# A change to a kernel

A Trainium2 kernel in Tile. Each change is traced through the code before it is run; then its result is given, and at the end why.

## The inputs

From the reference program:

~~~python
D_MODEL = 1024
BATCH = 1
SEQ = 512
DEPTH = 1
SB_HEADS = 8
SB_HEAD_DIM = 64
SB_WIDTH = SB_HEADS * SB_HEAD_DIM
Q_BLOCK = 128
CONV_GROUPS = 8
CONV_GROUP_DIM = 64
CONV_WIDTH = CONV_GROUPS * CONV_GROUP_DIM
CONV_KSIZE = 3
N_BRANCHES = 2
N_GROUPS = 4
EXPERTS_PER_GROUP = 8
N_EXPERTS = N_GROUPS * EXPERTS_PER_GROUP
TOP_K_IN_GROUP = 2
D_EXPERT = 256
NORM_EPS = 1e-6
IN_SIZES = (SB_WIDTH, SB_WIDTH, SB_WIDTH, CONV_WIDTH, CONV_WIDTH, CONV_WIDTH, D_MODEL, D_MODEL)
IN_PROJ_WIDTH = sum(IN_SIZES)
IN_SPLITS = tuple(int(s) for s in np.cumsum(IN_SIZES)[:-1])
GRID_W = 64
CTX_LEN = 256
EPS = 1e-6
N_HEADS = 8
N_KV_HEADS = 2
HEAD_DIM = 64
AXIS_ROPE_DIM = HEAD_DIM // 2
ROPE_THETA = 10000.0
HY_DIM = D_MODEL // 2
HY_ORDER = 2
HY_SHORT = 3
HY_EMB_BANDS = 16
HY_EMB_DIM = 1 + 2 * HY_EMB_BANDS
HY_FFN = 64
HY_FAST_DECAY = 0.3
HY_SLOW_DECAY = 1.5
HY_TARGET = 1e-2
Q_DIM = N_HEADS * HEAD_DIM
KV_DIM = N_KV_HEADS * HEAD_DIM
HY_COLS = (HY_ORDER + 1) * HY_DIM
def setup_inputs(seed=0):
    out = dict(first_inputs(seed))
    for name, value in second_inputs(seed + 1).items():
        if name != "x":
            out[name + "_2"] = value
    return out
def setup_inputs(seed=0):
    import zlib
    import numpy as np
    out = dict(_drawn_inputs(seed))
    spreads = {}
    factors = {'k_norm_g': 3.023,
     'b_router_group': 3.774,
     'b_router_expert': 2.779,
     'ctx_2': 3.385,
     'ada_b_2': 2.683,
     'norm_mix_g_2': 6.455,
     'norm_ffn_g_2': 28.336,
     'q_norm_g_2': 36.821,
     'k_norm_g_2': 38.227,
     'hy_conv_b_2': 6.514,
     'hf_b1_2': 7.449,
     'hf_b2_2': 6.213,
     'hf_b3_2': 4.853,
     'hf_freq_2': 8.0,
     'final_norm_g_2': 7.887}
    for name, (base, spread) in spreads.items():
        noise = np.random.default_rng([zlib.crc32(name.encode()), seed]).standard_normal(out[name].shape)
        drawn = base * np.exp(spread * noise) if base else spread * noise
        out[name] = __import__('jax').numpy.asarray(drawn.astype(out[name].dtype))
    for name, factor in factors.items():
        out[name] = (out[name] * factor).astype(out[name].dtype)
    return out
~~~

## The kernel

This version passes the check below. Parts that the changes do not touch are left out, as marked.

~~~python
import math
from contextlib import ExitStack
import numpy as np
import concourse.bass as bass
import concourse.tile as tile
from concourse import mybir
from concourse.masks import make_identity
F32 = mybir.dt.float32
F32R = mybir.dt.float32r
BF = mybir.dt.bfloat16
F16 = mybir.dt.float16
I32 = mybir.dt.int32
# ... lines 13 to 18 left out
D = 1024
# ... lines 20 to 34 left out
class Emit:
# ... lines 36 to 39 left out
    def dma(self, out, in_):
        return self.nc.sync.dma_start(out=out, in_=in_)
# ... lines 42 to 47 left out
    def split(self, hi, lo, src, eng=None):
        nc = self.nc
        nc.scalar.activation(hi, src, AF.Copy)
        (eng or nc.vector).tensor_tensor(lo, src, f32(hi), op=ALU.subtract)
    def wload(self, ap, pool=None, eng=None):
        w = (pool or self.wraw).tile([128, 1024], F32, name="wraw")
# ... lines 54 to 58 left out
        hi = self.whi.tile([128, 1024], F32R, name="whi")
        lo = self.wlo.tile([128, 1024], F32R, name="wlo")
        self.split(hi[:, :n], lo[:, :n], v, eng)
        return hi, lo
# ... lines 63 to 70 left out
        return self.ps2.tile([128, 512], F32, name="acc")
# ... lines 72 to 94 left out
    def x_tile(self):
        xp = self.xes.enter_context(self.tc.tile_pool(name="xp", bufs=1, side="right"))
        self.x = xp.tile([128, NT, D], F32, name="x_tok")
    def setup(self, es):
# ... lines 99 to 101 left out
        self.ps2 = es.enter_context(tc.tile_pool(name="ps2", bufs=2, space=PSUM))
        self.wraw = es.enter_context(tc.tile_pool(name="wraw", bufs=4))
        self.whi = es.enter_context(tc.tile_pool(name="whi", bufs=3))
        self.wlo = es.enter_context(tc.tile_pool(name="wlo", bufs=3))
# ... lines 106 to 158 left out
    def block1(self, es0):
# ... lines 160 to 163 left out
        with ExitStack() as es:
# ... lines 165 to 169 left out
            with ExitStack() as e2:
                at = e2.enter_context(tc.tile_pool(name="at", bufs=2))
# ... lines 172 to 182 left out
                def v_prep(c):
                    r = at.tile([128, 1280], F32, name="sg") if c < 2 else at.tile([128, 1284], F32, name="sn", bufs=SNB)
                    self.dma(r[:, :D], A["xT"][c])
                    raws.append(r)
                    for kk in range(2):
                        k = 2 * c + kk
                        h = r[:, kk * S:kk * S + S]
                        nc.scalar.activation(xh[:, k], h, AF.Copy, scale=gx[k])
                        nc.vector.scalar_tensor_tensor(xl[:, k], h, gx[k], f32(xh[:, k]), op0=ALU.mult, op1=ALU.subtract)
                    vw.append(self.wload(A["w1v"][c]))
# ... lines 193 to 226 left out
                em.close()
# ... lines 228 to 231 left out
                for t in range(NT):
                    p3 = pv[t].rearrange("p (h d) -> p h d", h=8)
                    nc.scalar.activation(vhl[:, t, :, 0:64], p3, AF.Copy, scale=rstd[:, t:t + 1])
                    nc.vector.scalar_tensor_tensor(vhl[:, t, :, 64:128], p3, rstd[:, t:t + 1], f32(vhl[:, t, :, 0:64]),
                                                   op0=ALU.mult, op1=ALU.subtract)
                nc.scalar.activation(vf, pv[0].rearrange("p (h d) -> p h d", h=8), AF.Copy, scale=rstd[:, 0:1])
# ... lines 238 to 244 left out
                def conv_tile(j):
# ... lines 246 to 255 left out
                    nc.scalar.activation(y, cu[:, :S], AF.Copy, scale=w[2])
# ... lines 257 to 273 left out
                def attn_head(p, par, qk):
# ... lines 275 to 292 left out
                    nc.scalar.activation(f[:, :1280], pz[:, :1280], AF.Sigmoid, scale=-1.0)
# ... lines 294 to 335 left out
                    of = at.tile([128, S], F32, name="of")
# ... lines 337 to 346 left out
            fill = Fill(self.ada(self.mes.enter_context(tc.tile_pool(name="ap", bufs=2, side="right"))))
            mg = self.mes.enter_context(tc.tile_pool(name="mg", bufs=1, side="right"))
            mh = mg.tile([128, KD, S], F32R, name="mh")
            ml = mg.tile([128, KD, S], F32R, name="ml")
            with ExitStack() as e2:
                self.banks(e2, 6)
                m2 = e2.enter_context(tc.tile_pool(name="mg2", bufs=2))
                for m in range(KD):
                    g = []
                    for i in range(2):
# ... lines 357 to 359 left out
                        g.append(s)
# ... lines 361 to 371 left out
    def out_proj(self, wd, mh, ml, tiles, gate=None, pool=None, fill=None):
# ... lines 373 to 393 left out
    def out_proj_tiles(self, wd, mh, ml, gate, pool, wpool):
# ... lines 395 to 411 left out
        for c in range(4):
            if c < 2:
                r = self.wraw.tile([128, 1024], F32, name="wraw")
# ... lines 415 to 419 left out
            ws.append(w)
# ... lines 421 to 428 left out
    def moe(self, fill):
# ... lines 430 to 436 left out
        with ExitStack() as es:
# ... lines 438 to 465 left out
            with ExitStack() as e2:
                r2 = e2.enter_context(tc.tile_pool(name="r2", bufs=2))
                mh, ml, ada = self.merged
                gb = r2.tile([128, D], F32, name="gb", bufs=1)
                self.dma(gb, A["g_ffn1"].to_broadcast([128, D]))
# ... lines 471 to 480 left out
                self.mes.close()
# ... lines 482 to 486 left out
                def row(t):
                    h2[t] = r2.tile([128, D], F32, name="h2", bufs=3)
                    stt(h2[t], self.x[:, t], rs[t // m][:, t % m:t % m + 1], gb, op0=ALU.mult, op1=ALU.mult)
                    self.store(h2d[t * 128:(t + 1) * 128, :], h2[t])
                def logits(t):
                    hT = []
                    for kk in range(2):
# ... lines 494 to 497 left out
                        hT.append(r2.tile([128, 512], F32, name="h2T", bufs=3))
# ... lines 499 to 621 left out
            def eload(ap):
                ne[0] += 1
                w = (we if ne[0] % 4 else self.wraw).tile([128, 1024], F32, name="wraw")
# ... lines 625 to 672 left out
            gw = T([NT], "gw")
            red(gw, ex, axis=AX.X, op=ALU.add)
            nc.vector.reciprocal(gw, gw)
# ... lines 676 to 681 left out
            tt(wt[:, 0], s2, gw, op=ALU.mult)
# ... lines 683 to 726 left out
            gs = [[eload(yt[t, c]) for c in range(2)] for t in range(NT)]
            ac, ve = nc.scalar.activation, nc.vector
            self.pes = ExitStack()
            self.xn = self.pes.enter_context(tc.tile_pool(name="xnp", bufs=1, side="right")).tile([128, NT, D], F32, name="xn4")
# ... lines 731 to 735 left out
            def add(t, c):
                stt(self.x[:, t], gs[t][c], wt[:, c, t:t + 1], self.x[:, t], op0=ALU.mult, op1=ALU.add)
# ... lines 738 to 761 left out
            ac(self.xn[:, 0], self.x[:, 0], AF.Copy, scale=ra[:, 0:1])
            ts(self.xn[:, 1], self.x[:, 1], ra[:, 1:2], None, op0=ALU.mult)
            next(B_), next(B_)
            ac(self.xn[:, 2], self.x[:, 2], AF.Copy, scale=ra[:, 2:3])
            rb = next(B_)
            ts(self.xn[:, 3], self.x[:, 3], rb, None, op0=ALU.mult)
    def ada(self, wpool):
# ... lines 769 to 775 left out
        for n in range(12):
# ... lines 777 to 781 left out
            for c in range(4):
                w = wpool.tile([128, 1024], F32, name="aw", bufs=3)
                self.dma(w, A["wada"][4 * n + c])
                for kk in range(2):
                    k = 2 * c + kk
                    for i in who:
# ... lines 788 to 793 left out
                        elif k == ADAP[0]:
                            nc.scalar.activation(acp[i], v, AF.Copy, scale=s_)
                        else:
                            t = wpool.tile([128, 512], F32, name="adt", bufs=1)
                            nc.scalar.activation(t, v, AF.Copy, scale=s_)
# ... lines 799 to 815 left out
    def modulated_T(self, xs, n, rstd, a, b, hh, hl, pool):
        nc = self.nc
        xn = pool.tile([128, n, D], F32, name="xn")
        for t in range(n):
            nc.scalar.activation(xn[:, t], xs(t), AF.Copy, scale=rstd[t])
        for k in range(KD):
# ... lines 822 to 825 left out
            if n == 4 and k % 2:
                nc.scalar.activation(f, p[:, :128 * n], AF.Identity, scale=a[:, k:k + 1], bias=b[:, k:k + 1])
# ... lines 828 to 831 left out
    def modulated_tile(self, t, rstd, a, b, hh, hl, pool, xn):
        nc = self.nc
        c = slice(t * 128, t * 128 + 128)
        nc.scalar.activation(xn, self.x[:, t], AF.Copy, scale=rstd)
        for kk in range(0, KD, 4):
            p = self.bank()
            f = pool.tile([128, 512], F32, name="hf", bufs=2)
            for k in range(4):
                o = slice(k * 128, k * 128 + 128)
                nc.tensor.transpose(p[:, o], xn[:, (kk + k) * 128:(kk + k) * 128 + 128], self.ident)
                if k % 2:
                    nc.scalar.activation(f[:, o], p[:, o], AF.Identity, scale=a[:, kk + k:kk + k + 1],
# ... lines 844 to 881 left out
    def dft_consts(self, pool, n):
        w = self.wraw.tile([128, 1024], F32, name="wraw")
# ... lines 884 to 905 left out
    def fold(self, sm, df, lo, up, i, eng=None):
        if i == 0:
            (eng or self.nc.vector).tensor_tensor(sm, lo, up, op=ALU.add)
            (eng or self.nc.vector).tensor_tensor(df, lo, up, op=ALU.subtract)
        else:
            stt = self.nc.vector.scalar_tensor_tensor
            stt(sm, lo, self.notlast[:, 0:1], up, op0=ALU.mult, op1=ALU.add)
            stt(df, up, self.notlast[:, 1:2], lo, op0=ALU.mult, op1=ALU.add)
# ... lines 914 to 927 left out
    def load_decay(self):
        n = self.ndecay = getattr(self, "ndecay", -1) + 1
        if n < 8:
            d = self.fpool.tile([128, 512], F32, name="fdec", bufs=2)
            self.dma(d, self.A["decay"][:, 2 * (n % 2) + n // 2 % 2])
            self.decays.append(d)
# ... lines 934 to 952 left out
    def filters(self, pool, psum):
# ... lines 954 to 962 left out
        for o in range(2):
# ... lines 964 to 967 left out
            for i in range(2):
                d = []
                for u in range(2):
# ... lines 971 to 1000 left out
                    d.append((sm, d1))
                    yield
                for j in range(2):
                    lo, up = d[0][j], d[1][j]
                    ab, ab2 = t512("fab"), t512("fab2")
                    self.fold(ab, ab2, lo, up, i)
# ... lines 1007 to 1037 left out
    def fillers(self):
# ... lines 1039 to 1043 left out
        self.filter_loads(fl.enter_context(tc.tile_pool(name="fl", bufs=1, side="right")))
        with ExitStack() as es:
            pool = es.enter_context(tc.tile_pool(name="fc", bufs=1, side="right"))
            yield from self.context(pool)
        with fl, ExitStack() as es:
            pool = es.enter_context(tc.tile_pool(name="ff", bufs=1, side="right"))
            psum = es.enter_context(tc.tile_pool(name="ffp", bufs=1, space=PSUM, side="right"))
            yield from self.filters(pool, psum)
    def block2(self, es0):
# ... lines 1053 to 1056 left out
        with ExitStack() as es:
# ... lines 1058 to 1069 left out
            with ExitStack() as e2:
# ... lines 1071 to 1073 left out
                def value(k):
# ... lines 1075 to 1079 left out
                    if k % 2:
                        nc.scalar.activation(f, p, AF.Identity, scale=sc, bias=bi)
                    else:
                        nc.scalar.activation(hh[:, k], p, AF.Identity, scale=sc, bias=bi)
# ... lines 1084 to 1093 left out
            self.man.close()
            self.pes.close()
            xd = tc.dram_tile([S, D], F32, name="xd2")
            self.store(xd.rearrange("(t p) d -> p t d", p=128), self.x)
            self.xes.close()
            with ExitStack() as e2:
                self.banks(e2, 6)
                ph = e2.enter_context(tc.tile_pool(name="hy", bufs=1))
                pw = e2.enter_context(tc.tile_pool(name="hyw", bufs=2))
# ... lines 1103 to 1108 left out
                for e in range(2):
                    w = self.wraw.tile([128, 1024], F32, name="wraw")
                    self.dma(w, A["dft"][e])
                    self.split(dh[:, e], dl[:, e], w, nc.gpsimd)
                for g in range(3):
                    ts_ = []
                    for j in range(4):
# ... lines 1116 to 1119 left out
                        nc.scalar.activation(o, p, AF.Identity, scale=w[1], bias=w[3])
                        stt(o[:, 0:S - 1], p[:, 1:S], w[0], o[:, 0:S - 1], op0=ALU.mult, op1=ALU.add)
                        stt(o[:, 1:S], p[:, 0:S - 1], w[2], o[:, 1:S], op0=ALU.mult, op1=ALU.add)
                        if g < 2:
                            f = pw.tile([128, S], F32, name="zf", bufs=4)
                            ts_.append(f)
# ... lines 1126 to 1145 left out
                for o in range(2):
# ... lines 1147 to 1172 left out
                    gs = [self.wload(A["idft"][c], eng=nc.gpsimd) for c in range(2)]
                    if o == 0:
                        for i in range(2):
                            P, Q = self.bank(), self.bank()
                            for p, (gh, gl), rows in ((P, gs[0], shared), (Q, gs[1], differ)):
                                for n, k in enumerate(rows):
# ... lines 1179 to 1189 left out
                            lo = pw.tile([128, S], F32, name="y2")
                            up = pw.tile([128, S], F32, name="y1")
                            if i == 0:
                                tt(lo, ps, Q, op=ALU.add)
                                tt(up, ps, Q, op=ALU.subtract)
                            else:
                                stt(lo, ps, self.notlast[:, 0:1], Q, op0=ALU.mult, op1=ALU.add)
                                stt(up, Q, self.notlast[:, 1:2], ps, op0=ALU.mult, op1=ALU.add)
                            tt(lo, lo, x1[:, 2 + i], op=ALU.mult)
                            tt(up, up, x1[:, i], op=ALU.mult)
                            sm = pw.tile([128, S], F32, name="y1")
                            df = pw.tile([128, S], F32, name="y2")
                            self.fold(sm, df, lo, up, i)
                            self.split(vhl[:, 0, i], vhl[:, 1, i], sm)
                            self.split(vhl[:, 0, 2 + i], vhl[:, 1, 2 + i], df)
                    else:
                        po = [self.bank() for _ in range(4)]
                        for c, rows in enumerate((shared, differ)):
                            gh, gl = gs[c]
                            for j in range(4):
                                p = po[j][:, c * 256:c * 256 + 256]
                                r = slice(j * 128, j * 128 + 128)
                                for n, k in enumerate(rows):
# ... lines 1213 to 1236 left out
            with ExitStack() as e2:
                at = e2.enter_context(tc.tile_pool(name="at2", bufs=2))
# ... lines 1239 to 1263 left out
                def q_prep(p_):
# ... lines 1265 to 1268 left out
                    for par in range(2):
# ... lines 1270 to 1272 left out
                        res.append(qs)
# ... lines 1274 to 1316 left out
                def values(h, pr, sm):
# ... lines 1318 to 1328 left out
                    if h % 2 == 0:
                        of.append(at.tile([128, S], F32, name="of2"))
# ... lines 1331 to 1341 left out
                for h in range(8):
                    cur = nxt
                    if h % 2 == 0 and h < 6:
                        nq.append(q_prep(h // 2 + 1))
# ... lines 1346 to 1353 left out
            mg = self.mes.enter_context(tc.tile_pool(name="mg2_", bufs=1, side="right"))
# ... lines 1355 to 1373 left out
                self.merged = mh, ml, g1, mg
    def top16(self, pool, src, n, vals, idx):
        nc = self.nc
        nc.vector.max(vals[:, 0:8], src)
        nc.vector.max_index(idx[:, 0:8], vals[:, 0:8], src)
        w = pool.tile([128, n], F32, name=f"mr{n}")
        nc.vector.match_replace(w, vals[:, 0:8], src, -3.0e38)
        nc.vector.max(vals[:, 8:16], w)
        nc.vector.max_index(idx[:, 8:16], vals[:, 8:16], w)
    def peer(self):
        tc, nc, A = self.tc, self.nc, self.A
        mm = nc.tensor.matmul
        tt, ts, stt = nc.vector.tensor_tensor, nc.vector.tensor_scalar, nc.vector.scalar_tensor_tensor
        red = nc.vector.tensor_reduce
        ND = NT - 1
        TD = 128 * ND
        gd = [tc.dram_tile([ND - 1, 128, 32, 128], F32, name=f"gd{j}") for j in range(4)]
        ad = tc.dram_tile([AHEAD, 128, TD], F32, name="ad")
        xd = tc.dram_tile([S, D], F32, name="xd")
        with ExitStack() as es:
            pp = es.enter_context(tc.tile_pool(name="pp", bufs=1))
            hh = pp.tile([128, KD, S], F32R, name="hph")
            hl = pp.tile([128, KD, S], F32R, name="hpl")
            ht = pp.tile([128, D], F32, name="htok")
            gg = pp.tile([128, 128], F32, name="gg")
            ei = pp.tile([128, 128], I32, name="ei")
            at = pp.tile([128, 128], F32, name="at")
            wt = pp.tile([128, 128], F32, name="wt")
            gy = pp.tile([128, D], F32, name="gy")
            g2 = pp.tile([128, D], F32, name="fg2")
            self.dma(g2, self.mod[0:1, 5 * D:6 * D].to_broadcast([128, D]))
            dn = es.enter_context(tc.tile_pool(name="dn", bufs=2))
            eb = es.enter_context(ExitStack())
            self.banks(eb, 6)
            a, b = self.pa, self.pb
            def u_chunk(c, eng=None):
                wh, wl = self.wload(A["puT"][c], eng=eng)
                p = self.acc()
                for k in range(KD):
                    s_ = slice(k * 128, k * 128 + 128)
                    self.mm3(p[:, :TD], wh[:, s_], wl[:, s_], hh[:, k, :TD], hl[:, k, :TD], k == 0, k == KD - 1)
                g = dn.tile([128, TD], F32, name="ga", bufs=4)
                nc.scalar.activation(g, p[:, :TD], AF.Gelu_apprx_tanh)
                if c < AHEAD:
                    self.dma(ad[c], g)
                    return None
                return g
            def ahead(n, eng=nc.gpsimd):
                for _ in range(n):
                    if nu[0] < AHEAD:
                        u_chunk(nu[0], eng)
                        nu[0] += 1
            nu = [0]
            with ExitStack() as e2s:
                pm = e2s.enter_context(tc.tile_pool(name="pm", bufs=1))
                mh, ml, g1, mg = self.merged
                r1 = pm.tile([128, D], F32, name="r1")
                r2 = pm.tile([128, D], F32, name="r2")
                self.dma(r1, self.mod[0:1, 4 * D:5 * D].to_broadcast([128, D]))
                self.dma(r2, A["g_ffn2"].to_broadcast([128, D]))
                stt(r1, r1, 1.0, r2, op0=ALU.add, op1=ALU.mult)
                self.dma(r2, self.mod[0:1, 3 * D:4 * D].to_broadcast([128, D]))
                proj = self.out_proj_tiles(A["w2o"], mh, ml, g1, mg, pm)
                next(proj)
                for t in range(NT):
                    next(proj, None)
                    xn = pm.tile([128, D], F32, name="xn", bufs=2)
                    ssq = self.small.tile([128, 1], F32, name="ssq1")
                    nc.scalar.activation(xn, self.x[:, t], AF.Square, accum_out=ssq)
                    rstd = self.row_rstd(ssq, 1, "rr1")
                    self.modulated_tile(t, rstd, a, b, hh, hl, pm, xn)
                    if t == ND - 1:
                        ahead(4, None)
                tt(ht, xn, r1, op=ALU.mult)
                tt(ht, ht, r2, op=ALU.add)
            self.store(xd.rearrange("(t p) d -> p t d", p=128), self.x)
            self.mes.close()
            self.xes.close()
            ga = es.enter_context(tc.tile_pool(name="gat", bufs=4, side="right"))
            er = es.enter_context(ExitStack())
# ... lines 1454 to 1460 stand in the diff
                    if i == 256:
                        return
                    ng[0] += 1
                    s = i % 128
                    if i == 128:
                        use(0)
# ... lines 1467 to 1473 stand in the diff
                    use(lag)
            def use(lag):
                while len(rows) > lag:
                    i, r = rows.pop(0)
                    s = i % 128
                    if i < GPOOL:
                        nc.gpsimd.tensor_tensor(r, r, ht, op=ALU.mult)
                        nc.scalar.activation(r, r, AF.Copy, accum_out=at[:, s:s + 1])
                    elif i < 128:
                        stt(r, r, 1.0, ht, op0=ALU.mult, op1=ALU.mult, accum_out=at[:, s:s + 1])
                    elif s == 0:
                        ts(gy, r, wt[:, 0:1], None, op0=ALU.mult)
                    else:
                        stt(gy, r, wt[:, s:s + 1], gy, op0=ALU.mult, op1=ALU.add)
            with ExitStack() as ek:
                pv = ek.enter_context(tc.tile_pool(name="pval", bufs=1))
                slot = pv.tile([128, 3, ND, 128], F32, name="slot")
                i16 = pv.tile([128, 2, 16], F16, name="i16")
                for half in range(2):
                    nc.gpsimd.iota(i16[:, half], pattern=[[1 + 3 * half, 16]], base=0, channel_multiplier=0,
                                   allow_small_or_imprecise_dtypes=True)
                pk = ek.enter_context(tc.tile_pool(name="pk", bufs=2))
                def scores(h):
                    val = pk.tile([128, NT, 2, 16], F32, name="tkv", bufs=3)
                    ixu = pk.tile([128, NT, 2, 16], U32, name="tki", bufs=3)
                    keys = pk.tile([128, 256], F32, name="keys")
                    self.dma(keys, A["pkeys"][h])
                    for half in range(2):
                        wh, wl = self.wload(A["pwq"][2 * h + half], eng=nc.gpsimd if h >= 0 else None)
                        ps = self.acc()
                        for k in range(KD):
                            c = slice(k * 128, k * 128 + 128)
                            self.mm3(ps, wh[:, c], wl[:, c], hh[:, k], hl[:, k], k == 0, k == KD - 1)
                        q = pk.tile([128, S], F32, name="pq")
                        nc.scalar.activation(q, ps, AF.Copy)
                        p3 = self.bank()
                        for t in range(NT):
                            c = slice(t * 128, t * 128 + 128)
                            mm(p3[:, c], lhsT=q[:, c], rhs=keys[:, half * 128:half * 128 + 128], start=True, stop=True)
                        sk = pk.tile([128, NT, 128], F32, name="sk")
                        nc.scalar.activation(sk, p3.rearrange("p (t n) -> p t n", t=NT), AF.Copy)
                        for t in range(NT):
                            self.top16(pk, sk[:, t], 128, val[:, t, half], ixu[:, t, half])
                        ahead(1)
                    return val, ixu
                def best16(h, val, ixu):
                    cand = pk.tile([128, NT, 80], F32, name="cand")
                    for o, i0, ni, nj in BLOCKS:
                        nc.gpsimd.tensor_tensor(
                            cand[:, :, o:o + ni * nj].rearrange("p t (i j) -> p t i j", i=ni),
                            val[:, :, 0, i0:i0 + ni, None].to_broadcast([128, NT, ni, nj]),
                            val[:, :, 1, None, 0:nj].to_broadcast([128, NT, ni, nj]), op=ALU.add)
                    best = pk.tile([128, NT, 16], F32, name="best")
                    pos = pk.tile([128, NT, 16], U32, name="pos")
                    for t in range(NT):
                        self.top16(pk, cand[:, t], 80, best[:, t], pos[:, t])
                    ahead(h % 2)
                    g = pk.tile([128, NT, 16], F32, name="gslot")
                    mx = pk.tile([128, NT], F32, name="bmx")
                    nm = pk.tile([128, NT], F32, name="bnm")
                    nc.scalar.activation(nm, best[:, :, 0], AF.Copy, scale=-1.0)
                    for t in range(NT):
                        nc.scalar.activation(g[:, t], best[:, t], AF.Exp, bias=nm[:, t:t + 1],
                                             accum_out=mx[:, t:t + 1])
                    nc.vector.reciprocal(mx, mx)
                    hs = slice(h * 16, h * 16 + 16)
                    tt(slot[:, 2, :, hs], g[:, :ND], mx[:, :ND, None].to_broadcast([128, ND, 16]), op=ALU.mult)
                    tt(gg[:, hs], g[:, ND], mx[:, ND:NT].to_broadcast([128, 16]), op=ALU.mult)
                    kf = pk.tile([128, NT, 2, 16], F16, name="kfl")
                    nc.scalar.activation(kf, ixu, AF.Copy)
                    u = [pk.tile([128, NT, 16], U32, name=f"pu{i}", bufs=1) for i in range(3)]
                    ts(u[0], pos, 2, 0x3c, op0=ALU.logical_shift_left, op1=ALU.bitwise_and)
                    ts(u[0], u[0], 0x40, None, op0=ALU.bitwise_or)
                    ts(u[1], pos, 4, 7, op0=ALU.logical_shift_right, op1=ALU.bitwise_xor)
                    tt(u[2], u[0], u[1], op=ALU.logical_shift_right)
                    tt(u[1], u[2], u[1], op=ALU.logical_shift_left)
                    tt(u[0], u[0], u[1], op=ALU.bitwise_xor)
                    ts(u[0], u[0], 0x3c, None, op0=ALU.bitwise_and)
                    e = pk.tile([128, 2, NT, 16], F32, name="e12")
                    for half in range(2):
                        pu = pk.tile([128, NT * 16, 2], F16, name=f"pu2{half}")
                        nc.scalar.activation(pu, (u[0] if half else u[2]).rearrange("p t k -> p (t k)")[:, :, None]
                                             .to_broadcast([128, NT * 16, 2]), AF.Copy)
                        eq = pk.tile([128, NT * 16, 16], F16, name="eq", bufs=2)
                        tt(eq.rearrange("p n (i j) -> p n i j", j=2), pu[:, :, None].to_broadcast([128, NT * 16, 8, 2]),
                           i16[:, half].rearrange("p (i j) -> p i j", j=2)[:, None].to_broadcast([128, NT * 16, 8, 2]),
                           op=ALU.is_equal)
                        eq4 = eq.rearrange("p (t k) i -> p t k i", t=NT)
                        tt(eq4, eq4, kf[:, :, half, None, :].to_broadcast([128, NT, 16, 16]), op=ALU.mult)
                        for n in (8, 4):
                            tt(eq[:, :, 0:n], eq[:, :, 0:n], eq[:, :, n:2 * n], op=ALU.add)
                        red(e[:, half].rearrange("p t k -> p (t k)"), eq[:, :, 0:4], axis=AX.X, op=ALU.add)
                    nc.scalar.activation(slot[:, 0:2, :, hs], e[:, :, :ND], AF.Copy)
                    ef = pk.tile([128, 16], F32, name="ef")
                    stt(ef, e[:, 0, ND], 128.0, e[:, 1, ND], op0=ALU.mult, op1=ALU.add)
                    nc.scalar.activation(ei[:, hs], ef, AF.Copy)
                cur = scores(0)
                for h in range(8):
                    nxt = scores(h + 1) if h < 7 else None
                    if h == 7:
                        ahead(TRANS)
                    best16(h, *cur)
                    if h:
                        gather(2)
                    cur = nxt
                for t in range(ND):
                    c = slice(t * 32, t * 32 + 32)
                    p = self.bank()
                    for j in range(3):
                        nc.tensor.transpose(p[:, j * 128:j * 128 + 128], slot[:, j, t], self.ident)
                    v = [p[:, j * 128:j * 128 + 128].rearrange("p (q n) -> p q n", n=4) for j in range(3)]
                    for i in range(2):
                        for j in range(2):
                            nc.scalar.activation(eT[:, c, j, :, i], v[j], AF.Copy)
                        nc.scalar.activation(eT[:, c, 2, :, i], v[2], AF.Copy, scale=WSCALE)
                    for i in range(2):
# ... lines 1590 to 1596 stand in the diff
                i1 = spare[:, 0:128]
                nc.gpsimd.iota(i1, pattern=[[1, 128]], base=0, channel_multiplier=0,
                               allow_small_or_imprecise_dtypes=True)
                ih = spare[:, 128:192].bitcast(F16).rearrange("p (a b) -> p a b", b=2)
                nc.vector.tensor_copy(spare[:, 128:192].bitcast(F16), i1)
                nu0, ng0 = nu[0], ng[0]
                for t in range(ND):
                    for q in range(32):
                        e = eT[:, t * 32 + q].rearrange("p j n i -> p (j n) i")
                        o = p2.tile([128, 8, 64, 2], F16, name="oh", bufs=3)
                        tt(o, ih[:, None].to_broadcast([128, 8, 64, 2]),
                           e[:, 0:8, None].to_broadcast([128, 8, 64, 2]), op=ALU.is_equal)
                        w = p2.tile([128, 8, 64, 2], F16, name="ohw", bufs=3)
                        for j in range(2):
                            tt(w[:, 4 * j:4 * j + 4], o[:, 4:8],
                               e[:, 8 + 4 * j:12 + 4 * j, None].to_broadcast([128, 4, 64, 2]), op=ALU.mult)
                        p = self.bank()
                        for i in range(4):
# ... lines 1615 to 1631 stand in the diff
            TG = TD - 128
            def v_prep(c, g, ah=None, al=None):
                if g is None:
                    g = dn.tile([128, TD], F32, name="ga", bufs=4)
# ... lines 1636 to 1650 stand in the diff
                return c, ah, al, wh, wl
            def v_mm(v, t):
                c, ah, al, wh, wl = v
                s_ = slice(t * 128, t * 128 + 128)
                for n in range(2):
                    o = slice(n * 512, n * 512 + 512)
                    self.mm3(yp[2 * t + n], ah[:, s_], al[:, s_], wh[:, o], wl[:, o], c == 0, c == 127)
            left = 256 - ng[0]
            n0 = int(left * GSHARE)
            em = es.enter_context(ExitStack())
# ... lines 1661 to 1666 stand in the diff
                    v_mm(v, t)
                g = ng_
                if c < AHEAD:
# ... lines 1670 to 1676 stand in the diff
            em.close()
            xl = {}
            for t in [ND] + list(range(ND)):
                xl[t] = self.wraw.tile([128, 1024], F32, name="wraw")
                self.dma(xl[t], xd[t * 128:t * 128 + 128, :])
            def last_norm(t):
                x, o = xl[t], ga.tile([128, D], F32, name="grow")
                ssq = self.small.tile([128, 2], F32, name="ssq2")
                for n in range(2):
                    c = slice(n * 512, n * 512 + 512)
                    tt(o[:, c], yp[2 * t + n] if t < ND else gy[:, c], g2[:, c], op=ALU.mult)
                    tt(x[:, c], x[:, c], o[:, c], op=ALU.add)
                    nc.scalar.activation(o[:, c], x[:, c], AF.Square, accum_out=ssq[:, n:n + 1])
                s_ = self.small.tile([128, 1], F32, name="ssq1")
                tt(s_, ssq[:, 0:1], ssq[:, 1:2], op=ALU.add)
                rstd = self.row_rstd(s_, 1, "rr1")
                for n in range(2):
                    c = slice(n * 512, n * 512 + 512)
                    stt(x[:, c], x[:, c], rstd, ht[:, c], op0=ALU.mult, op1=ALU.mult)
                    self.dma(self.out[t * 128:t * 128 + 128, c], x[:, c])
            last_norm(ND)
            for t in range(ND):
                for v in vl:
                    v_mm(v, t)
                last_norm(t)
    def everything(self):
        tc = self.tc
        with ExitStack() as es:
            self.setup(es)
            self.xes = es.enter_context(ExitStack())
            self.block1(es)
            fill = Fill(self.fillers())
            self.moe(fill)
            fill(None)
            self.block2(es)
            self.peer()
AHEAD = 80
ADAP = (3, 5, 7)
WE = 11
MFILL = 28
RSTEP = 256
SWB, SNB = 1, 2
TRANS = 4
GH = 66
BLOCKS = ((0, 0, 2, 16), (32, 2, 2, 8), (48, 4, 4, 4), (64, 8, 8, 2))
GLAST = 122
GPOOL = 16
GSHARE = 0.34
OVERFLOW = True
FPOOL = False
HE = (lambda n: n.vector, lambda n: n.gpsimd, lambda n: n.vector, lambda n: n.gpsimd)
WSCALE = 2.0 ** 14
EMPTY = 4096
MAGIC = 1.5 * 2.0 ** 23
TWO_PI = (6.28125, 1.9350051879882812e-3, 3.0199159819376e-07)
PI_LO = 3.1415925
V_G1 = 0
V_QG1 = 8
V_KG1 = 9
V_CW = 10
V_QG2 = 22
V_KG2 = 23
V_C = 32
V_CC = 40
V_GM2 = 48
V_GF2 = 56
V_HF = 64
V_HC = 68
NVEC = 116
def mtiles(w):
    k, m = w.shape
    return np.ascontiguousarray(w.reshape(k // 128, 128, m // 128, 128).transpose(2, 1, 0, 3)).reshape(m // 128, 128, k)
def ktiles(w):
    k, m = w.shape
    return np.ascontiguousarray(w.reshape(k // 256, 2, 128, m // 512, 512).transpose(3, 0, 2, 1, 4)).reshape(-1, 128, 1024)
def cols(v):
    return v.reshape(-1, 128).T
def tables():
    tr = np.arange(S)[::-1]
    inv = 10000.0 ** (-np.arange(0, 32, 2) / 32.0)
# ... lines 1757 to 1766 left out
    lo, hi = math.log(1e-2) / 0.3, math.log(1e-2) / 1.5
    dec = np.exp(-t01[:, None] * np.abs(np.linspace(hi, lo, 512)))
# ... lines 1769 to 1870 left out
~~~

## The check

Each version is built for the chip and then run in the instruction-level simulator with its race detector on. The run must end, and the outputs must be finite and agree with the reference within bounds. A version can fail by a data race, a semaphore race, a deadlock, NaN or inf, wrong values, a read of memory that it has not written, or a refusal by the build. The simulator fills memory that was never written with NaN and refuses most reads of bytes that still belong to an earlier tile. Tile gives a tile its slot at its first write; tiles of one tag take their slots in the order in which the code first writes them, while other ready work may be reordered; a deadlock over slots is found when the kernel is built.

## Change 1, to the kernel above

~~~diff
--- before.py
+++ after.py
@@ -1454,7 +1454,7 @@
             er_ = er.enter_context(tc.tile_pool(name="er", bufs=1, side="right"))
             eT = er_.tile([128, TD // 4, 4, 4, 2], F16, name="eT")
             es.enter_context(tc.manual_schedule(engines={mybir.EngineType.Pool}))
-            ng, rows = [0], []
+            ng, rows, more = [0], [], []
             def gather(n, lag=2):
                 for _ in range(n):
                     i = ng[0]
@@ -1467,7 +1467,8 @@
                         self.dma(ht, A["g_fin"].to_broadcast([128, D]))
                         nc.scalar.activation(wt, at, AF.Gelu_apprx_tanh)
                         nc.gpsimd.tensor_tensor(wt, wt, gg, op=ALU.mult)
-                    r = ga.tile([128, D], F32, name="grow")
+                    r = more[0].tile([128, D], F32, name="grow2", bufs=3) if more and i % 7 > 3 else \
+                        ga.tile([128, D], F32, name="grow")
                     nc.gpsimd.indirect_dma_start(out=r, out_offset=None, in_=A["pu" if i < 128 else "pvr"],
                                                  in_offset=bass.IndirectOffsetOnAxis(ap=ei[:, s:s + 1], axis=0))
                     rows.append((i, r))
@@ -1590,7 +1591,9 @@
                         stt(eT[:, c, 3, :, i], v[2], WSCALE, eT[:, c, 2, :, i], op0=ALU.mult, op1=ALU.subtract)
             ev = es.enter_context(ExitStack())
             pg = ev.enter_context(tc.tile_pool(name="pg", bufs=1))
-            gs = pg.tile([128, 128, 128], F32, name="gs")
+            gb = pg.tile([128, 128 - AHEAD, 128], F32, name="gsb")
+            ga_ = er.enter_context(tc.tile_pool(name="pga", bufs=1, side="right")).tile([128, AHEAD, 128], F32, name="gsa")
+            gsp = (ga_, 0, AHEAD), (gb, AHEAD, 128)
             with ExitStack() as ek:
                 p2 = ek.enter_context(tc.tile_pool(name="pg2", bufs=2))
                 spare = self.wr.rearrange("p k e -> p (k e)")
@@ -1615,17 +1618,20 @@
                             for j in range(2):
                                 mm(p[:, i * 128:i * 128 + 128], lhsT=o[:, i].rearrange("p a b -> p (a b)"),
                                    rhs=w[:, 4 * j + i].rearrange("p a b -> p (a b)"), start=j == 0, stop=j == 1)
-                        nc.scalar.activation(gs[:, :, q * 4:q * 4 + 4], p.rearrange("p (t e) -> p e t", t=4), AF.Copy,
-                                             scale=1.0 / WSCALE)
+                        pe = p.rearrange("p (t e) -> p e t", t=4)
+                        for g_, lo, up in gsp:
+                            nc.scalar.activation(g_[:, :, q * 4:q * 4 + 4], pe[:, lo:up], AF.Copy, scale=1.0 / WSCALE)
                         n = 32 * t + q + 1
                         ahead(nu0 + (AHEAD - nu0) * n // (32 * ND) - nu[0], None)
                         gather(ng0 + GH * n // (32 * ND) - ng[0], 3)
                     if t < ND - 1:
                         for j in range(4):
-                            self.dma(gd[j][t], gs[:, j * 32:j * 32 + 32])
+                            for g_, lo, up in gsp:
+                                lo_, up_ = max(lo, j * 32), min(up, j * 32 + 32)
+                                if lo_ < up_:
+                                    self.dma(gd[j][t][:, lo_ - j * 32:up_ - j * 32], g_[:, lo_ - lo:up_ - lo])
                 ahead(AHEAD)
-            er.close()
-            vs = ev.enter_context(tc.tile_pool(name="vs", bufs=2))
+            vs = None
             eb.close()
             py = es.enter_context(tc.tile_pool(name="py", bufs=1, space=PSUM))
             yp = [py.tile([128, 512], F32, name=f"yp{i}") for i in range(2 * ND)]
@@ -1636,15 +1642,16 @@
                     self.dma(g, ad[c])
                 gw = dn.tile([128, TD], F32, name="gw", bufs=4)
                 self.dma(gw[:, :TG], gd[c // 32][:, :, c % 32].rearrange("t a n -> a t n"))
-                if c < 4 or c >= 126:
+                if c < AHEAD or c >= 126:
                     wh, wl = self.wload(A["pv"][c])
                 else:
-                    w = self.wraw.tile([128, 1024], F32, name="wraw")
+                    w = vs.tile([128, 1024], F32, name="vraw", bufs=3)
                     self.dma(w, A["pv"][c])
                     wh, wl = vs.tile([128, 1024], F32R, name="vhi"), vs.tile([128, 1024], F32R, name="vlo")
                     self.split(wh, wl, w)
                 nc.gpsimd.tensor_tensor(gw[:, :TG], gw[:, :TG], g[:, :TG], op=ALU.mult)
-                nc.gpsimd.tensor_tensor(gw[:, TG:], gs[:, c], g[:, TG:], op=ALU.mult)
+                gt = ga_[:, c] if c < AHEAD else gb[:, c - AHEAD]
+                nc.gpsimd.tensor_tensor(gw[:, TG:], gt, g[:, TG:], op=ALU.mult)
                 if ah is None:
                     ah, al = dn.tile([128, TD], F32R, name="wah"), dn.tile([128, TD], F32R, name="wal")
                 self.split(ah, al, gw)
@@ -1661,6 +1668,10 @@
             em.enter_context(tc.manual_schedule(engines={mybir.EngineType.DVE}))
             g = None
             for c in range(124):
+                if c == AHEAD:
+                    er.close()
+                    vs = ev.enter_context(tc.tile_pool(name="vs", bufs=2, side="right"))
+                    more.append(vs)
                 ng_ = u_chunk(c + 1) if AHEAD <= c + 1 < 128 else None
                 v = v_prep(c, g)
                 for t in range(ND):
@@ -1670,7 +1681,7 @@
                     m = 256 - left + n0 * (c + 1) // AHEAD
                 else:
                     m = 256 - left + n0 + (left - n0) * min(c + 1 - AHEAD, GLAST - AHEAD) // (GLAST - AHEAD)
-                gather(m - ng[0], 3)
+                gather(m - ng[0], 6 if more else 3)
             use(0)
             gl = [g] + [u_chunk(c) for c in (125, 126, 127)]
             vl = [v_prep(124 + i, gl[i], *((hh[:, i, :TD], hl[:, i, :TD]) if i > 1 else ())) for i in range(4)]
~~~

### Trace

1. The diff, in order.
 - `more` is a new list beside `ng, rows`.
 - Row tiles: when `more` is set and `i % 7 > 3`, the row goes to tag `grow2` (bufs 3) of `more[0]`, otherwise to `grow` of `ga` (bufs 4).
 - `gs` [128,128,128] is split into `ga_` (c 0..79, right side, under `er`) and `gb` (c 80..127, left).
 - The evacuation of `p` becomes two activations. The store to `gd` becomes per-part slices.
 - `er.close()` leaves its place and `vs = None` stands there.
 - `v_prep`: `wload` for c < 80, `vs` tiles (`vraw` bufs 3, `vhi`, `vlo`) for 80..125, and `gt` picks `ga_` or `gb`.
 - At `c == AHEAD`: `er.close()`, `vs` opens on the right, and `more` receives it.
 - The lag in the last loop is `6 if more else 3`.

2. Constants. S = 512 gives NT = 4, ND = 3, TD = 384, TG = 256. AHEAD = 80.

3. The split table. `gsp = (ga_, 0, AHEAD), (gb, AHEAD, 128)`; `pe[:, lo:up]` has 80 and 48 rows, matching the destinations' 80 and 48. Source is PSUM and the engine is ScalarE, which the Trainium skill's PSUM page lets read PSUM. Every column `q * 4 : q * 4 + 4` for q = 0..31 is written, so all 128 token columns exist. Closed.

4. The stores. For j = 0, 1 only the first part meets `lo_ < up_`. For j = 2, `ga_` gives 64..80 into `gd[2][t][:, 0:16]`, and `gb` gives 80..96, read as `g_[:, 0:16]`, into `[:, 16:32]`. For j = 3, `gb` gives `g_[:, 16:48]` into 0..32. Each of the 128 rows is stored once per t. `v_prep` reads `gd[c // 32][:, :, c % 32]`, the same index. Closed.

5. `gt = ga_[:, c] if c < AHEAD else gb[:, c - AHEAD]`: c = 79 reads `ga_[:, 79]`, c = 80 reads `gb[:, 0]`, c = 127 reads `gb[:, 47]`. All written for t = 2 in step 3. Does any read of `ga_` follow `er.close()`? The close stands at the top of trip c = 80, and the last `ga_` read is in trip 79. Closed.

6. Pool nesting. The right side holds `gat`, then `er`, then `pga`. `er.close()` unwinds `pga` and `er`, then `vs` opens above `gat`. At the end `ev` unwinds before `gat`. Order is last in, first out. Closed.

7. Space. While the one-hot loop runs, 24 KiB + 40 KiB equals the former 64 KiB. From c = 80 the right side gives back 40 KiB of `ga_` plus 6 KiB of `eT` and takes `vs`: 12 for `vraw`, 8 + 8 for `vhi` and `vlo`, 12 for `grow2`, 40 KiB. It fits in the freed range. Closed.

8. Is `vs` used before it is set? `v_prep` takes `vs.tile` only for 80 <= c < 126, and the assignment comes at the top of trip 80. `vs` is a variable of the enclosing function, so the closure sees the new value. Closed.

9. Row slots in the steady state. `gather` writes row i and then calls `use(lag)`. With lag 6, rows i-6..i-1 are still pending when row i is written. Seven consecutive i hold four residues 0..3 and three residues 4..6, against 4 and 3 slots. The steady state fits exactly, with none spare. Does the entry into it also fit? At entry the pending rows were all placed in `grow`, whatever their residue.

10. The value of `ng` at entry. `gather(2)` runs for h = 1..7, which is 14. The one-hot loop ends at `ng0 + GH * 96 // 96` = 14 + 66 = 80. `left` = 176, and `n0 = int(176 * 0.34)` = 59. In trip 79, m = 80 + 59 = 139, one row more than trip 78's 138, so row 138 is gathered with lag 3. Pending after it: rows 136, 137, 138, all in `grow`.

11. Trip 80: m = 139 + 117 * 1 // 42 = 141. Row 139: 139 % 7 = 6, to `grow2`. Row 140: residue 0, to `grow`. `grow` now holds 136, 137, 138, 140, all four slots. Five rows are pending, so `use(6)` pops nothing.

12. Trip 81: m = 139 + 234 // 42 = 144, rows 141, 142, 143 with residues 1, 2, 3, all `grow`.
 - Row 141 needs a slot and none is free. Six rows are pending after it, so no use is emitted by its own call to `use`.
 - Row 142: seven pending, and use of 136 is emitted. Row 143: seven again, and use of 137 is emitted.
 - Uses of 136 and 137 are DVE instructions (`stt(gy, r, ...)`) on rows already requested. Both can run while Pool waits, so they free slots for 141 and 142.
 - `grow` then holds 138, 140, 141, 142. Row 143 needs a fifth slot, which only the use of 138 can free.

13. Where is the use of 138? It is emitted after row 144 is appended, in trip 82 (m = 139 + 351 // 42 = 147). Before it, in code order, trip 82 emits `v_prep(82, g)`: the Pool instruction `nc.gpsimd.tensor_tensor(gw[:, :TG], ...)`, then `self.split(ah, al, gw)`, whose subtraction runs on `nc.vector` because `eng` is None.

14. Could the use of 138 overtake that subtraction? `em.enter_context(tc.manual_schedule(engines={mybir.EngineType.DVE}))` covers this loop, and Pool is under `manual_schedule` from `es`. The body of `manual_schedule` is not printed; its name and its engine sets point to code order on those engines. Under it the ring is:
 - the indirect DMA of row 143 on Pool waits for a `grow` slot, that is for the use of 138 on DVE;
 - the use of 138 stands behind `al = gw - ah` of trip 82 on DVE;
 - that subtraction waits for the Pool product `gw` of trip 82;
 - that product stands behind row 143's DMA on Pool.
 No member can start.

15. Could another slot free? Rows 140, 141 and 142 are used after 138 in `rows.pop(0)` order. Row 139 sits in `grow2`, another tag. The last `grow` user, `last_norm`, comes after the loop. Nothing breaks the ring.

16. Remaining places. The `vs` tiles land on the former `eT` and `ga_` bytes; `eT` is last read in the one-hot loop and `ga_` by the Pool product of trip 79, and both precede the ring. Tile orders slot reuse by releases, so no race shows there. In `v_mm` nothing changes. Closed.

17. Weighing. The split, the stores and the pool move hold. The fault is the change of lag from 3 to 6 with three old rows still in `grow`: at row 143 five live rows claim four slots, and the freeing instruction lies beyond a Pool product queued behind the waiting DMA. The counts are fixed at trace time, so no schedule that keeps the two manual orders avoids it, and the build should find it. The remaining doubt is the unseen body of `manual_schedule`. Forecast: deadlock over `grow` slots.

Verdict before the run: it deadlocks (chance of passing: 6 in 100).

### Result

The version deadlocked.

~~~text
DeadlockException: Deadlock detected!
Tile gw_19467 (needed by I-19468, InstDMACopy from kernel.py::41) is waiting for a slot of tag 'gw' (without tag= or offset=, a tile's tag is its name) of pool 'dn' (bufs=4); all of that tag's slots are held by gw_19152, gw_19232, gw_19312, gw_19387.
Tile grow_19114 (needed by I-19117, InstDMACopy from kernel.py::1472) is waiting for a slot of tag 'grow' (without tag= or offset=, a tile's tag is its name) of pool 'gat' (bufs=4); all of that tag's slots are held by grow_18957, grow_19036, grow_19105, grow_19109.
Tile wraw_19514 (needed by I-19515, InstDMACopy from kernel.py::41) is waiting for a slot of tag 'wraw' (without tag= or offset=, a tile's tag is its name) of pool 'wraw' (bufs=4); all of that tag's slots are held by wraw_19199, wraw_19279, wraw_19354, wraw_19434.
Tile vraw_19469 (needed by I-19470, InstDMACopy from kernel.py::41) is waiting for a slot of tag 'vraw' (without tag= or offset=, a tile's tag is its name) of pool 'vs' (bufs=3); all of that tag's slots are held by vraw_19234, vraw_19314, vraw_19389.
Tile vhi_19316 (needed by I-19318, InstActivation from kernel.py::50) is waiting for a slot of tag 'vhi' (without tag= or offset=, a tile's tag is its name) of pool 'vs' (bufs=2); all of that tag's slots are held by vhi_19156, vhi_19236.
Tile whi_19436 (needed by I-19438, InstActivation from kernel.py::50) is waiting for a slot of tag 'whi' (without tag= or offset=, a tile's tag is its name) of pool 'whi' (bufs=3); all of that tag's slots are held by whi_19201, whi_19281, whi_19356.
Tile acc_19360 (needed by I-19361, InstMatmult from kernel.py::65) is waiting for a slot of tag 'acc' (without tag= or offset=, a tile's tag is its name) of pool 'ps2' (bufs=2); all of that tag's slots are held by acc_19205, acc_19285.
If the tiles on a line above must be live at the same time, raise bufs= for their tag or give some of them another tag.
[cut]
~~~

## Trying a fix

Steps 11 to 14 found this: in the 'grow' line, grow_19114 is row 143, and the four holders grow_18957, grow_19036, grow_19105 and grow_19109 are rows 138, 140, 141 and 142. Lag 3 must last through trip 81; the other lines likely follow from that ring.

~~~diff
--- before.py
+++ after.py
@@ -1682,5 +1682,5 @@
                 else:
                     m = 256 - left + n0 + (left - n0) * min(c + 1 - AHEAD, GLAST - AHEAD) // (GLAST - AHEAD)
-                gather(m - ng[0], 6 if more else 3)
+                gather(m - ng[0], 6 if c > AHEAD + 1 else 3)
             use(0)
             gl = [g] + [u_chunk(c) for c in (125, 126, 127)]
~~~

With lag 3 in trips 80 and 81, the uses of 136, 137 and 138 come before rows 141, 142 and 143, and only 141 to 143 stay pending. From row 144 on, every row reuses the slot of its like row seven earlier, whose use is already emitted: row 147 finds 140 used, row 148 finds 141 used. The remaining risk is a fault hidden so far, in the move of `vs` onto the bytes of `eT` and `ga_` or in unprinted lines. Chance of passing: 86 in 100.

The patched version passed the check.

The run confirms that the deadlock is gone; the patched version was not run on a chip. The patch cures the fault, keeps both row tags, and gives up the longer lag for rows 139 to 143 only. "Lag 3 must last through trip 81" is too strong: lag 4 there would also emit the use of 138 before row 143. "every row reuses the slot" fails for 144 and 145, which take unused `grow2` slots.

## Why change 1 failed

Tile grants a slot at a tile's first write, so in a fixed queue order the use that frees the slot must not depend on work queued behind the waiting DMA. The rule comes from the slot rules under the check, the code and the message. Before the change, lag 3 with four `grow` slots emitted the use of row i-4 before row i asked.

On a chip. The build stops while the instructions are being ordered, so no program exists and nothing reaches a chip.

The trace in hindsight. Steps 9 to 14 decided it: the steady state fits exactly, the entry does not. Step 14 rested on the body of `manual_schedule`, which is not printed; the deadlock bears out its reading that Pool and DVE keep code order. The patched version keeps the split table, the stores and the pool moves, and passed with them, so those closures stand.

To carry over. When a row ring is split over two tags by index and its lag is raised mid-stream, count the slots through the changeover with the rows still pending in the old tag, not only in the steady state. Then check whether the use that frees the next slot must wait, by its own queue's order or by data, for work that stands behind the waiting DMA on that DMA's queue.
